# Forgetting-attention phase: where the statistics pass puts its discarded exponentials

A Trainium2 kernel in raw Bass, reviewed for correctness before it was run.

## The reference

~~~python
import jax, jax.numpy as jnp
from jax import lax
import numpy as np
D_MODEL = 1024
BATCH = 1
SEQ = 2048
DEPTH = 2
CHUNK = 64
D_MIX = D_MODEL
N_GROUPS = 4
GROUP_W = D_MIX // N_GROUPS
HEAD_DIM = 64
N_HEADS_G = GROUP_W // HEAD_DIM
FOX_BLOCK = 128
SWA_WINDOW = 128
SWA_CHUNKS = SWA_WINDOW // CHUNK
SWA_KV_HEADS = 2
KV_W = SWA_KV_HEADS * HEAD_DIM
RWKV_LORA = 64
RWKV_PRE = 3 * GROUP_W + 2 * RWKV_LORA
CONV_WIDTH = 3
ROPE_THETA = 10000.0
EPS = 1e-6
RWKV_LN_EPS = 64e-5
IN_COLS = (GROUP_W, GROUP_W, GROUP_W, N_HEADS_G, GROUP_W,
           RWKV_PRE, GROUP_W,
           GROUP_W, KV_W, KV_W, GROUP_W,
           GROUP_W, GROUP_W, GROUP_W, GROUP_W)
D_IN = 3 * GROUP_W + N_HEADS_G + GROUP_W + RWKV_PRE + GROUP_W + GROUP_W + 2 * KV_W + GROUP_W + 4 * GROUP_W
kernel_name = "hybrid_fox_rwkv7_swa_shortconv_trunk"
def _split(t, sizes):
    idx = np.cumsum(np.array(sizes))[:-1].tolist()
    return jnp.split(t, idx, axis=-1)
def _rmsnorm(x, g):
    x32 = x.astype(jnp.float32)
    y = x32 * lax.rsqrt(jnp.mean(x32 * x32, axis=-1, keepdims=True) + EPS)
    return (y * g.astype(jnp.float32)).astype(x.dtype)
def _heads(t):
    B, S, W = t.shape
    return t.reshape(B, S, W // HEAD_DIM, HEAD_DIM)
def _rope(t, pos):
    half = t.shape[-1] // 2
    inv = ROPE_THETA ** (-jnp.arange(half, dtype=jnp.float32) / half)
    ang = pos.astype(jnp.float32)[:, None] * inv[None, :]
    cos = jnp.cos(ang)[None, :, None, :].astype(t.dtype)
    sin = jnp.sin(ang)[None, :, None, :].astype(t.dtype)
    t1, t2 = t[..., :half], t[..., half:]
    return jnp.concatenate([t1 * cos - t2 * sin, t2 * cos + t1 * sin], axis=-1)
def _fox_attention(q, k, v, f_logit, b_f, q_norm, k_norm):
    B, S, H, Dh = q.shape
    q = _rmsnorm(q, q_norm)
    k = _rmsnorm(k, k_norm)
    log_f = jax.nn.log_sigmoid((f_logit + b_f).astype(jnp.float32))
    Ft = jnp.cumsum(log_f, axis=1).transpose(0, 2, 1)
    nb = S // FOX_BLOCK
    qb = q.reshape(B, nb, FOX_BLOCK, H, Dh).transpose(1, 0, 2, 3, 4)
    Fb = Ft.reshape(B, H, nb, FOX_BLOCK).transpose(2, 0, 1, 3)
    scale = Dh ** -0.5
    kpos = jnp.arange(S)
    def block(args):
        i, qi, Fi = args
        s = jnp.einsum("bqhd,bkhd->bhqk", qi, k, preferred_element_type=jnp.float32) * scale
        s = s + Fi[..., :, None] - Ft[:, :, None, :]
        qpos = i * FOX_BLOCK + jnp.arange(FOX_BLOCK)
        s = jnp.where(kpos[None, :] <= qpos[:, None], s, -jnp.inf)
        p = jax.nn.softmax(s, axis=-1)
        return jnp.einsum("bhqk,bkhd->bqhd", p.astype(v.dtype), v)
    out = lax.map(block, (jnp.arange(nb), qb, Fb))
    return out.transpose(1, 0, 2, 3, 4).reshape(B, S, H * Dh)
def _rwkv7_time_mix(pre, mu, w0, w_up, a0, a_up, k_k, k_a, r_k, ln_g, ln_b):
    B, S, _ = pre.shape
    f32 = jnp.float32
    shifted = jnp.pad(pre, ((0, 0), (1, 0), (0, 0)))[:, :-1]
    xs = pre + (shifted - pre) * mu
    r, k, v, wd, ad = _split(xs, (GROUP_W, GROUP_W, GROUP_W, RWKV_LORA, RWKV_LORA))
    w = (w0 + jnp.tanh(wd) @ w_up).astype(f32)
    decay = jnp.exp(-jnp.exp(-jax.nn.softplus(-w) - 0.5))
    a = jax.nn.sigmoid((a0 + ad @ a_up).astype(f32))
    kk = _heads(k.astype(f32) * k_k.astype(f32))
    kk = kk / jnp.maximum(jnp.sqrt(jnp.sum(kk * kk, axis=-1, keepdims=True)), 1e-12)
    k_eff = k.astype(f32) * (1.0 + (a - 1.0) * k_a.astype(f32))
    r_h, w_h, k_h, v_h, a_h = (_heads(t) for t in (r.astype(f32), decay, k_eff, v.astype(f32), a))
    def step(state, inp):
        r_t, w_t, k_t, v_t, kk_t, a_t = inp
        sa = jnp.einsum("bhvk,bhk->bhv", state, -kk_t)
        state = (state * w_t[:, :, None, :] + sa[..., None] * (kk_t * a_t)[:, :, None, :]
                 + v_t[..., None] * k_t[:, :, None, :])
        return state, jnp.einsum("bhvk,bhk->bhv", state, r_t)
    seq = tuple(jnp.moveaxis(t, 1, 0) for t in (r_h, w_h, k_h, v_h, kk, a_h))
    state0 = jnp.zeros((B, N_HEADS_G, HEAD_DIM, HEAD_DIM), f32)
    _, y = lax.scan(step, state0, seq)
    y = jnp.moveaxis(y, 0, 1)
    mean = jnp.mean(y, axis=-1, keepdims=True)
    var = jnp.mean((y - mean) ** 2, axis=-1, keepdims=True)
    y = ((y - mean) * lax.rsqrt(var + RWKV_LN_EPS)).reshape(B, S, GROUP_W)
    y = y * ln_g.astype(f32) + ln_b.astype(f32)
    bonus = jnp.sum(r_h * k_h * r_k.astype(f32), axis=-1, keepdims=True) * v_h
    y = y + bonus.reshape(B, S, GROUP_W)
    return y.astype(pre.dtype)
def _swa_attention(q, k, v, sinks, q_norm, k_norm, pos):
    q = _rope(_rmsnorm(q, q_norm), pos)
    k = _rope(_rmsnorm(k, k_norm), pos)
    B, S, Hq, Dh = q.shape
    Hkv = k.shape[2]
    G = Hq // Hkv
    nc = S // CHUNK
    qc = q.reshape(B, nc, CHUNK, Hkv, G, Dh)
    def band(t):
        tc = t.reshape(B, nc, CHUNK, Hkv, Dh)
        padded = jnp.pad(tc, ((0, 0), (SWA_CHUNKS - 1, 0), (0, 0), (0, 0), (0, 0)))
        return jnp.concatenate([padded[:, j:j + nc] for j in range(SWA_CHUNKS)], axis=2)
    kb, vb = band(k), band(v)
    s = jnp.einsum("bcqhgd,bckhd->bchgqk", qc, kb, preferred_element_type=jnp.float32) * (Dh ** -0.5)
    key_chunk = (jnp.arange(nc)[:, None] - (SWA_CHUNKS - 1)
                 + jnp.arange(SWA_CHUNKS * CHUNK)[None, :] // CHUNK)
    s = jnp.where((key_chunk >= 0)[None, :, None, None, None, :], s, -jnp.inf)
    sink = jnp.broadcast_to(sinks.astype(jnp.float32).reshape(1, 1, Hkv, G, 1, 1), s.shape[:-1] + (1,))
    p = jax.nn.softmax(jnp.concatenate([s, sink], axis=-1), axis=-1)[..., :-1]
    out = jnp.einsum("bchgqk,bckhd->bcqhgd", p.astype(v.dtype), vb)
    return out.reshape(B, S, Hq * Dh)
def _short_conv(b_gate, c_gate, x_in, conv_w):
    u = c_gate * x_in
    y = lax.conv_general_dilated(u, conv_w[:, None, :], window_strides=(1,),
                                 padding=[(CONV_WIDTH - 1, 0)],
                                 dimension_numbers=("NWC", "WIO", "NWC"),
                                 feature_group_count=GROUP_W)
    return b_gate * y
def _hybrid_layer(x, pos, norm_g, w_in, fox_b_f, fox_q_norm, fox_k_norm, rwkv_mu, rwkv_w0,
                  rwkv_w_up, rwkv_a0, rwkv_a_up, rwkv_k_k, rwkv_k_a, rwkv_r_k, rwkv_ln_g,
                  rwkv_ln_b, swa_sinks, swa_q_norm, swa_k_norm, conv_w, w_out):
    B, S, _ = x.shape
    h = _rmsnorm(x, norm_g)
    proj = h @ w_in
    (fq, fk, fv, ff, fg, r_pre, rg, sq, sk, sv, sg, cb, cc, cx, cg) = _split(proj, IN_COLS)
    y_fox = _fox_attention(_heads(fq), _heads(fk), _heads(fv), ff, fox_b_f, fox_q_norm, fox_k_norm)
    y_rwkv = _rwkv7_time_mix(r_pre, rwkv_mu, rwkv_w0, rwkv_w_up, rwkv_a0, rwkv_a_up,
                             rwkv_k_k, rwkv_k_a, rwkv_r_k, rwkv_ln_g, rwkv_ln_b)
    y_swa = _swa_attention(_heads(sq), _heads(sk), _heads(sv), swa_sinks, swa_q_norm, swa_k_norm, pos)
    y_conv = _short_conv(cb, cc, cx, conv_w)
    mixed = jnp.concatenate([y_fox * jax.nn.silu(fg), y_rwkv * jax.nn.silu(rg),
                             y_swa * jax.nn.silu(sg), y_conv * jax.nn.silu(cg)], axis=-1)
    return x + mixed @ w_out
def setup_inputs(seed: int = 0) -> dict:
    key = jax.random.key(seed)
    ks = jax.random.split(key, 24)
    f32 = jnp.float32
    L = DEPTH
    def nrm(k, shape, scale):
        return jax.random.normal(k, shape, f32) * scale
    return {
        "x": nrm(ks[0], (BATCH, SEQ, D_MODEL), 1.0),
        "norm_g": 1.0 + nrm(ks[1], (L, D_MODEL), 0.02),
        "w_in": nrm(ks[2], (L, D_MODEL, D_IN), D_MODEL ** -0.5),
        "fox_b_f": 2.0 + nrm(ks[3], (L, N_HEADS_G), 0.5),
        "fox_q_norm": 1.0 + nrm(ks[4], (L, HEAD_DIM), 0.02),
        "fox_k_norm": 1.0 + nrm(ks[5], (L, HEAD_DIM), 0.02),
        "rwkv_mu": jax.random.uniform(ks[6], (L, RWKV_PRE), f32),
        "rwkv_w0": -3.0 + nrm(ks[7], (L, GROUP_W), 0.5),
        "rwkv_w_up": nrm(ks[8], (L, RWKV_LORA, GROUP_W), 0.1 * RWKV_LORA ** -0.5),
        "rwkv_a0": nrm(ks[9], (L, GROUP_W), 0.1),
        "rwkv_a_up": nrm(ks[10], (L, RWKV_LORA, GROUP_W), 0.5 * RWKV_LORA ** -0.5),
        "rwkv_k_k": 0.85 + nrm(ks[11], (L, GROUP_W), 0.05),
        "rwkv_k_a": 1.0 + nrm(ks[12], (L, GROUP_W), 0.05),
        "rwkv_r_k": nrm(ks[13], (L, N_HEADS_G, HEAD_DIM), 0.1),
        "rwkv_ln_g": 1.0 + nrm(ks[14], (L, GROUP_W), 0.02),
        "rwkv_ln_b": nrm(ks[15], (L, GROUP_W), 0.02),
        "swa_sinks": nrm(ks[16], (L, N_HEADS_G), 0.5),
        "swa_q_norm": 1.0 + nrm(ks[17], (L, HEAD_DIM), 0.02),
        "swa_k_norm": 1.0 + nrm(ks[18], (L, HEAD_DIM), 0.02),
        "conv_w": nrm(ks[19], (L, CONV_WIDTH, GROUP_W), CONV_WIDTH ** -0.5),
        "w_out": nrm(ks[20], (L, D_MIX, D_MODEL), D_MIX ** -0.5),
    }
def reference(x, norm_g, w_in, fox_b_f, fox_q_norm, fox_k_norm, rwkv_mu, rwkv_w0, rwkv_w_up,
              rwkv_a0, rwkv_a_up, rwkv_k_k, rwkv_k_a, rwkv_r_k, rwkv_ln_g, rwkv_ln_b,
              swa_sinks, swa_q_norm, swa_k_norm, conv_w, w_out):
    pos = jnp.arange(x.shape[1])
    for l in range(DEPTH):
        x = _hybrid_layer(x, pos, norm_g[l], w_in[l], fox_b_f[l], fox_q_norm[l], fox_k_norm[l],
                          rwkv_mu[l], rwkv_w0[l], rwkv_w_up[l], rwkv_a0[l], rwkv_a_up[l],
                          rwkv_k_k[l], rwkv_k_a[l], rwkv_r_k[l], rwkv_ln_g[l], rwkv_ln_b[l],
                          swa_sinks[l], swa_q_norm[l], swa_k_norm[l], conv_w[l], w_out[l])
    return x
_drawn_inputs = setup_inputs
def setup_inputs(seed=0):
    import zlib
    import numpy as np
    out = dict(_drawn_inputs(seed))
    spreads = {}
    factors = {'fox_q_norm': 8.0,
     'fox_k_norm': 8.0,
     'rwkv_w_up': 8.0,
     'rwkv_a0': 3.029,
     'rwkv_k_k': 4.39,
     'rwkv_ln_g': 7.222,
     'rwkv_ln_b': 6.724,
     'swa_sinks': 8.0,
     'swa_q_norm': 8.0,
     'swa_k_norm': 8.0}
    for name, (base, spread) in spreads.items():
        noise = np.random.default_rng([zlib.crc32(name.encode()), seed]).standard_normal(out[name].shape)
        drawn = base * np.exp(spread * noise) if base else spread * noise
        out[name] = __import__('jax').numpy.asarray(drawn.astype(out[name].dtype))
    for name, factor in factors.items():
        out[name] = (out[name] * factor).astype(out[name].dtype)
    return out
~~~

## The kernel before

This version failed with a data race:

~~~text
RaceCondition: Single-core race (core 0)
WRITE(fx_junk) without proper synchronization with prior op WRITE(fx_junk) which is Activation instruction #507, but this WRITE is only synchronized with Activation instructions through #506.
Prior Instruction I-6974 : ACT Activation wait:S[fx_m_rdy]>=1 out=[dt.bfloat16@fx_junk_set:[[512, 128], [1, 128]], dt.float32@fx_ls0_set:[[128, 128], [1, 1]]] in=[dt.float32@fx_SS0_set:[[512, 128], [1, 128]], dt.float32@fx_nm0_set:[[128, 128], [1, 1]], 1, 0] func=ActivationFunctionType.Exp  update:S[fx_x_done]++1
Current Instruction I-6976 : ACT Activation wait:S[fx_m_rdy]>=2 out=[dt.bfloat16@fx_junk_set:[[512, 128], [1, 128]], dt.float32@fx_ls0_set+64:[[128, 128], [1, 1]]] in=[dt.float32@fx_SS1_set:[[512, 128], [1, 128]], dt.float32@fx_nm0_set+64:[[128, 128], [1, 1]], 1, 0] func=ActivationFunctionType.Exp  update:S[fx_x_done]++1
~~~

Parts that the change does not touch are left out, as marked.

~~~python
import concourse.bass as bass
from concourse import mybir
from contextlib import ExitStack
import numpy as np
F32 = mybir.dt.float32
F32R = mybir.dt.float32r
BF16 = mybir.dt.bfloat16
ALU = mybir.AluOpType
ACT = mybir.ActivationFunctionType
AX = mybir.AxisListType
L, T, DM = 2, 2048, 1024
GW, HD, NH = 256, 64, 4
DIN = 3972
KC = DM // 128
TB = 512
NB = T // TB
NT = T // 128
PAD = 64
CH = 64
R_FQ, R_FK, R_FV, R_FF, R_FG = 0, 256, 512, 768, 772
R_PRE, R_RG, R_SQ, R_SK, R_SV, R_SG = 1028, 1924, 2180, 2436, 2564, 2692
R_CB, R_CC, R_CX, R_CG = 2948, 3204, 3460, 3716
C_NG, C_MU, C_W0, C_A0, C_KK, C_KA, C_RK, C_LG, C_LB = 0, 8, 15, 17, 19, 21, 23, 25, 27
C_GN, C_CW, C_SINK, C_BF, NPAR = 29, 36, 42, 46, 47
C_GATHER = 1152
C_SPREAD = C_GATHER + 7 * 14
NCONST = C_SPREAD + 7 * 128
EPS, LN_EPS = 1e-6, 64e-5
CDEC = -0.5 * float(np.exp(-0.5))
class Phase:
# ... lines 31 to 37 left out
    def sb(self, n, shape, dt=F32):
        return self.ctx.enter_context(self.nc.sbuf_tensor(f"{self.name}_{n}", shape, dt))
    def ps(self, n, shape, dt=F32):
        return self.ctx.enter_context(self.nc.psum_tensor(f"{self.name}_{n}", shape, dt))
    def sem(self, n):
        self.sems.append(self.nc.alloc_semaphore(f"{self.name}_{n}"))
# ... lines 44 to 47 left out
def phase_transpose(nc, consts, source, target, projT=None):
    with ExitStack() as ctx:
        to_channels = projT is not None
        P = Phase(nc, ctx, "lx" if to_channels else "sx")
# ... lines 52 to 118 left out
class Projector:
# ... lines 120 to 150 left out
    def pe_tile(self, pe, q, m=128):
        M = self.nc.tensor.matmul
# ... lines 153 to 180 left out
def phase_project(nc, l, xT, w_in, par, consts, projT, h_hi, h_lo):
    with ExitStack() as ctx:
        P = Phase(nc, ctx, "pj")
        pars = P.sb("pars", [128, NPAR])
        ones = P.sb("ones", [128, 128])
        NX, XB = 4, 256
# ... lines 187 to 192 left out
        J = Projector(P, nc, l, w_in, h_hi, h_lo, projT)
        block = ctx.enter_context(nc.Block())
        HK = KC // 2
        NBX = T // XB
# ... lines 197 to 219 left out
        def _(act):
            A = nc.scalar.activation
# ... lines 222 to 228 left out
            for i in range(NBX):
# ... lines 230 to 234 left out
                act.drain()
                A(rst[:], rst[:], ACT.Exp, scale=-0.5).then_inc(s["r_rdy"], 1)
                for c in (0, HK):
                    act.wait_ge(s["h_rdy"], 1)
# ... lines 239 to 290 left out
        def _(v):
            V = nc.vector
# ... lines 293 to 315 left out
PREP_FILL = (("th", 16), ("lora", 24), ("ssk", 20), ("bs", 36))
SCAN_FILL = (("tok", 6), ("mk", 4), ("s3", 5), ("s4", 5), ("s5", 7), ("s6", 6), ("s7", 7), ("s8", 6), ("s9", 7), ("wz", 7), ("g", 8), ("c0", 8), ("c1", 20))
# ... lines 318 to 324 left out
def phase_rwkv_prep(nc, l, projT, par, lora, consts, rw, pend, w_in, h_hi, h_lo):
    with ExitStack() as ctx:
        P = Phase(nc, ctx, "rp")
        two = range(2)
        PB = 256
        NU = T // PB
# ... lines 331 to 344 left out
        J = Projector(P, nc, l, w_in, h_hi, h_lo, projT)
# ... lines 346 to 389 left out
        def _(v):
            V = nc.vector
# ... lines 392 to 454 left out
        def _(act):
            A = nc.scalar.activation
            C = nc.scalar.copy
# ... lines 458 to 461 left out
            def body(i, q, row, follows):
# ... lines 463 to 470 left out
                for p in two:
                    A(lw[:, p, :], pw[:, p, :], ACT.Tanh, bias=half[:, C_W0 + p:C_W0 + p + 1], scale=0.5)
                for p in two:
                    ins = A(ta2[:, p, :], pa[:, p, :], ACT.Tanh, bias=half[:, C_A0 + p:C_A0 + p + 1], scale=0.5)
                ins.then_inc(s["t_rdy"], 1)
                evac("lora")
                act.wait_ge(s["cum_rdy"], 1)
                act.sem_inc(s["cum_rdy"], -1)
                A(pi[:], cum[:], ACT.Exp, scale=-1.0)
                A(pq[:], cmp_[:], ACT.Exp)
                A(pp[:], cum[:], ACT.Exp).then_inc(s["exp_rdy"], 1)
                act.wait_ge(s["mx_rdy"], 1)
                act.sem_inc(s["mx_rdy"], -1)
                A(nrm, nrm, ACT.Ln)
                act.drain()
                A(nrm, nrm, ACT.Exp, scale=-0.5).then_inc(s["nrm_rdy"], 1)
                if follows is not None:
                    J.act_split(act, 1 - q)
# ... lines 489 to 498 left out
        def _(pe):
            M = nc.tensor.matmul
# ... lines 501 to 528 left out
def phase_rwkv_scan(nc, l, rw, pend, consts, masks, mixT, w_in, projT, h_hi, h_lo):
    with ExitStack() as ctx:
        P = Phase(nc, ctx, "rs")
# ... lines 532 to 546 left out
        S = P.sb("S", [64, 2, NH, 64])
        yst = P.sb("yst", [64, NH, 128])
        bk = P.ps("bk", [128, 6, 512])
        J = Projector(P, nc, l, w_in, h_hi, h_lo, projT)
# ... lines 551 to 604 left out
        def _(pe):
# ... lines 606 to 608 left out
            def body(t, row, e):
# ... lines 610 to 616 left out
                for h in range(NH):
                    N_ = M(bank(0)[:, h, :], a_[:, h, 0, :], b_[:, h, :], start=True, stop=True)
                N_.then_inc(s["n_rdy"], 1)
                for h in range(NH):
                    N_ = M(two12[:, h], b_[:, h, :], a_[:, h], start=True, stop=True)
# ... lines 622 to 627 left out
                for h in range(NH):
                    Tr(bk[:, 4, h * 64:(h + 1) * 64], k_[:, h, :], ident[0:64, 0:64])
                    N_ = Tr(bk[:, 4, 256 + h * 64:256 + (h + 1) * 64], v_[:, h, :], ident[0:64, 0:64])
# ... lines 631 to 634 left out
                for h in range(NH):
                    N_ = M(bank(0)[:, h, :], Dt[:, h, :], D[:, h, :], start=True, stop=True)
# ... lines 637 to 639 left out
                for h in range(NH):
                    N_ = M(bank(3)[:, h, :], D[:, h, :], Dt[:, h, :], start=True, stop=True)
# ... lines 642 to 644 left out
                for h in range(NH):
                    N_ = M(two45[:, h], k_[:, h, :], a_[:, h], start=True, stop=True)
# ... lines 647 to 652 left out
                for h in range(NH):
                    N_ = M(bank(0)[:, h, :], px[:, h, 0, :], p2[:, h, :], start=True, stop=True)
                N_.then_inc(s["s3a"], 1)
                for h in range(NH):
                    N_ = M(two12[:, h], p2[:, h, :], px[:, h], start=True, stop=True)
# ... lines 658 to 663 left out
                for h in range(NH):
                    N_ = M(bank(3)[:, h, :], p4t[:, h, :], p4[:, h, :], start=True, stop=True)
# ... lines 666 to 668 left out
                for h in range(NH):
                    N_ = M(bank(0)[:, h, :], p4[:, h, :], x1[:, h, :], start=True, stop=True)
# ... lines 671 to 674 left out
                for h in range(NH):
                    N_ = M(bank(4, 64)[:, h, :], ak[:, h, 0, :], vm[:, h, :], start=True, stop=True)
# ... lines 677 to 681 left out
                for h in range(NH):
                    N_ = M(bank(1)[:, h, :], p8[:, h, :], x1[:, h, :], start=True, stop=True)
                N_.then_inc(s["s5"], 1)
                fill("s5")
                for xr, sa, sd, xa, yd, E, sx, f1, f2 in (("x4", "s6a", "s6d", "x4_a", "y_d", E1, "s7", "s6", "s7"), ("x5", "s8a", "s8d", "x5_a", "y2_d", E2, "s9", "s8", "s9")):
                    pe.wait_ge(s[xr], 1)
                    pe.sem_inc(s[xr], -1)
                    for h in range(NH):
                        N_ = Tr(bank(2)[:, h, :], x1[:, h, :], ident[:])
                    N_.then_inc(s[sa], 1)
                    for h in range(NH):
                        N_ = M(bank(3)[:, h, :], E[:, h, :], x1[:, h, :], start=True, stop=True)
# ... lines 694 to 699 left out
                    for h in range(NH):
                        N_ = M(bank(1)[:, h, :], xn[:, h, :], yy[:, h, :], start=True, stop=True)
# ... lines 702 to 707 left out
                for h in range(NH):
                    N_ = M(bank(2)[:, h, :], x1[:, h, :], aq[:, h, :], start=True, stop=True)
# ... lines 710 to 715 left out
                for h in range(NH):
                    N_ = M(bk[0:64, 1, h * 128:(h + 1) * 128], wz[:, h, 0:64], arb[:, h, :], start=True, stop=True)
# ... lines 718 to 721 left out
                for h in range(NH):
# ... lines 723 to 725 left out
                    N_ = M(o, gt[:, h, 0, :], S[:, 0, h, :], start=False, stop=True)
# ... lines 727 to 730 left out
                for h in range(NH):
# ... lines 732 to 735 left out
                    N_ = M(o[:, 64:128], S[:, 1, h, :], m1[:, h, 64:128], start=False, stop=True)
                N_.then_inc(s["y_m"], 1)
                for h in range(NH):
# ... lines 739 to 741 left out
                    N_ = M(o, gt[:, h, 1, :], S[:, 1, h, :], start=False, stop=True)
# ... lines 743 to 748 left out
        def _(v):
            v.wait_ge(s["c_in"], 48)
            V = nc.vector
# ... lines 752 to 813 left out
        def _(act):
# ... lines 815 to 818 left out
            C = nc.scalar.copy
# ... lines 820 to 877 left out
def phase_head_norm(nc, l, projT, par, consts, rope, fa):
    with ExitStack() as ctx:
        P = Phase(nc, ctx, "hn")
        tiles = [(r * 128, False) for r in range(4)] + [(R_SQ + r * 128, True) for r in range(3)]
        NX, NR = len(tiles), 2 * len(tiles)
# ... lines 883 to 918 left out
        def _(act):
            A = nc.scalar.activation
            for j in range(NX):
# ... lines 922 to 926 left out
                if j == 1:
                    act.wait_ge(s["z_rdy"], 1)
                    act.sem_inc(s["z_rdy"], -1)
                    A(g[:], g[:], ACT.Exp, scale=-1.0)
                    act.drain()
                    A(g[:], g[:], ACT.Ln, bias=1.0).then_inc(s["e_rdy"], 1)
            act.wait_ge(s["cum_rdy"], 1)
            act.sem_inc(s["cum_rdy"], -1)
# ... lines 935 to 938 left out
            act.drain()
            A(rs[:], rs[:], ACT.Exp, scale=-0.5).then_inc(s["r_rdy"], 1)
        @block.tensor
        def _(pe):
            M = nc.tensor.matmul
            for q in range(2):
                pe.sem_inc(sq_free[q], 1)
            pe.wait_ge(s["c_in"], 64)
            for j in range(NX):
                pe.wait_ge(sq_rdy[j % 2], 1)
                pe.sem_inc(sq_rdy[j % 2], -1)
                for c in range(0, T, TB):
                    ins = M(bk[0][0:NR, c:c + TB], gather[:, j, :], sq[j % 2][:, c:c + TB], start=(j == 0), stop=(j == NX - 1))
                ins.then_inc(sq_free[j % 2], 1)
            pe.drain().then_inc(s["ss_rdy"], 1)
            pe.wait_ge(s["r_rdy"], 1)
            pe.sem_inc(s["r_rdy"], -1)
            for n, (j, turn) in enumerate(steps):
                pe.wait_ge(s["bk_free"], 1)
                pe.sem_inc(s["bk_free"], -1)
                for c in range(0, T, TB):
                    if turn:
                        ins = M(bk[n % 2][:, c:c + TB], perm[:], x[j][:, c:c + TB], start=True, stop=True)
                    else:
                        ins = M(bk[n % 2][:, c:c + TB], spread[:, j, :], rs[:, c:c + TB], start=True, stop=True)
                ins.then_inc(s["bk_rdy"], 1)
        @block.vector
        def _(v):
            V = nc.vector
            v.wait_ge(s["f_in"], 16)
            v.sem_inc(s["f_in"], -16)
            v.wait_ge(s["c_in"], 64)
            V.tensor_scalar(f[:], f[:], pars[0:4, C_BF:C_BF + 1], None, ALU.add)
            v.drain()
            V.scalar_tensor_tensor(g[:], f[:], -1.0, f[:], ALU.mult, ALU.max).then_inc(s["z_rdy"], 1)
            V.tensor_copy(gsc[:], pars[:, C_GN:C_GN + 7])
            v.drain()
            for c in (0, 4):
                V.tensor_scalar(gsc[:, c:c + 2], gsc[:, c:c + 2], HD ** -0.5, None, ALU.mult)
            V.memset(one[:], 1.0)
            V.memset(F4[:, 2:4, :], 1.0)
            v.wait_ge(s["e_rdy"], 1)
            v.sem_inc(s["e_rdy"], -1)
            V.scalar_tensor_tensor(f[:], f[:], 0.0, g[:], ALU.min, ALU.subtract)
            v.drain()
            V.tensor_tensor_scan(g[:], one[:], f[:], 0.0, ALU.mult, ALU.add).then_inc(s["cum_rdy"], 1)
            v.wait_ge(s["fhi_rdy"], 1)
            v.sem_inc(s["fhi_rdy"], -1)
            V.scalar_tensor_tensor(F4[:, 1, :], g[:], -1.0, F4[:, 0, :], ALU.mult, ALU.subtract).then_inc(s["F_rdy"], 1)
            v.wait_ge(s["ss_rdy"], 1)
            v.sem_inc(s["ss_rdy"], -1)
            V.tensor_scalar(rs[:], bk[0][0:NR, :], 1.0 / HD, EPS, ALU.mult, ALU.add).then_inc(s["v_rdy"], 1)
            v.drain().then_inc(s["bk_free"], 2)
            for n, (j, turn) in enumerate(steps):
                v.wait_ge(s["bk_rdy"], 1)
                v.sem_inc(s["bk_rdy"], -1)
                if turn:
                    if j == 4:
                        v.wait_ge(s["rope_in"], 16)
                        v.sem_inc(s["rope_in"], -16)
                    v.drain()
                    V.tensor_tensor(sw[:], bk[n % 2][:], cs[:, 1, :], ALU.mult).then_inc(s["bk_free"], 1)
                    V.tensor_tensor(x[j][:], x[j][:], cs[:, 0, :], ALU.mult)
                    v.drain()
                    V.tensor_tensor(x[j][:], x[j][:], sw[:], ALU.add).then_inc(s["o_rdy"], 1)
                else:
                    V.scalar_tensor_tensor(x[j][:], x[j][:], gsc[:, j:j + 1], bk[n % 2][:], ALU.mult, ALU.mult).then_inc(s["bk_free"], 1)
                    if not tiles[j][1]:
                        v.drain().then_inc(s["o_rdy"], 1)
def phase_fox(nc, l, projT, fa, consts, mixT):
    with ExitStack() as ctx:
        P = Phase(nc, ctx, "fx")
        two = range(2)
        NQ, QT = T // TB, TB // 128
        KX = HD + 4
        ident, cm = P.sb("ident", [128, 128]), P.sb("cm", [128, 128])
        identb, cmb = P.sb("identb", [128, 128], BF16), P.sb("cmb", [128, 128], BF16)
        rq, rk = ([P.sb(f"{n}{h}", [HD, T]) for h in two] for n in ("rq", "rk"))
        rv = P.sb("rv", [128, T])
        Q1, K1 = ([[P.sb(f"{n}{p}{h}", [128, T], F32R) for h in two] for p in two] for n in ("qa", "ka"))
        Q2, K2 = ([[P.sb(f"{n}{p}{h}", [KX, T], F32R) for h in two] for p in two] for n in ("qb", "kb"))
        vs = [P.sb(f"vs{p}", [128, NT, 128]) for p in two]
        NP = 3
        prob = [P.sb(f"prob{q}", [128, 2, TB]) for q in range(NP)]
        junk = P.sb("junk", [128, TB], BF16)
        nm, ls = ([P.sb(f"{n}{p}", [128, 2, NT, NQ]) for p in two] for n in ("nm", "ls"))
        dd, ee = P.sb("dd", [128, 2, QT, NQ]), P.sb("ee", [128, 2, QT, NQ])
        mx, sm, nl = (P.sb(n, [128, 2 * QT, 1]) for n in ("mx", "sm", "nl"))
        LS = P.sb("LS", [128, 2 * QT, KX])
        yo = P.sb("yo", [128, 2, TB])
        SS = [P.ps(f"SS{q}", [128, TB]) for q in two]
        ST = [P.ps(f"ST{q}", [128, 2, TB]) for q in two]
        O, LT = P.ps("O", [128, TB]), P.ps("LT", [128, TB])
        names = ("c_in", "c_rdy", "a_split", "d_split", "p_split", "s_rdy", "m_rdy", "x_done", "d_rdy", "e_rdy", "sum_rdy", "ln_rdy", "nl_rdy", "lse_rdy",
                 "lt_rdy", "lt_free", "l_rdy", "v_rdy", "t_rdy", "p_rdy", "pv_done", "o_free", "yo_rdy", "yo_st")
        s = {n: P.sem(n) for n in names}
        raw_in = [P.sem(f"raw_in{b}") for b in range(NQ)]
        block = ctx.enter_context(nc.Block())
        stat = [(Q, t, c, h) for Q in range(NQ) for t in range(QT * Q, QT * Q + QT) for c in range(Q + 1) for h in two]
        main = [(Q, j) for Q in range(NQ) for j in range(QT * Q + QT)]
        NS, NM = len(stat), len(main)
        LEAD = 40
        def width(t, c):
            return min(TB, (t + 1) * 128 - c * TB)
        def plan():
            order, pending, done = [], [], [0, 0]
            def put(*e):
                order.append(e)
                for w in [w for w in pending if w[0] <= len(order)]:
                    pending.remove(w)
                    put(*w[1])
            def stats(p, upto):
                while done[p] < min(upto, NS):
                    n = done[p]
                    Q = stat[n][0]
                    if n == 0 or stat[n - 1][0] != Q:
                        put("v", p, Q)
                    put("s", p, n)
                    done[p] += 1
                    if p == 0 and Q + 1 < NQ and n == 3 + stat.index((Q, QT * Q, 0, 0)):
                        put("r", 0, Q + 1)
                    if done[p] == NS or stat[done[p]][0] != Q:
                        at = len(order)
                        pending.extend((at + w, (k, p, Q)) for k, w in (("x", 2), ("y", 5), ("z", 8), ("l", 12)))
            put("r", 0, 0)
            stats(0, LEAD)
            for p in two:
                for n, (Q, j) in enumerate(main):
                    while any(w[1] == ("l", p, Q) for w in pending):
                        put(*pending.pop(0)[1])
                    put("m", p, n)
                    stats(p, LEAD + 2 * (n + 1))
                    if p == 0 and n >= 6 and n % 3 == 0 and n < 6 + 3 * NQ:
                        put("r", 1, (n - 6) // 3)
                    if p == 0 and n >= NM - LEAD // 2:
                        stats(1, 2 * (n + 1) - 2 * NM + LEAD)
            return order
        order = plan()
        lt_n = {}
        for k, p, x in order:
            for h in (two if k == "l" else (0,) if k == "v" else ()):
                lt_n[k, p, x, h] = len(lt_n) + 1
        @block.sync
        def _(sp):
            sp.dma_start(ident[:], consts[:, 0:128]).then_inc(s["c_in"], 16)
            sp.dma_start(cm[:], consts[:, 1024:1152]).then_inc(s["c_in"], 16)
            for p in two:
                for b in range(NQ):
                    cols, tok = slice(b * TB, (b + 1) * TB), slice(PAD + b * TB, PAD + (b + 1) * TB)
                    if p:
                        sp.wait_ge(s["a_split"], b + 1)
                        sp.wait_ge(s["d_split"], b + 1)
                        sp.wait_ge(s["p_split"], b + 1)
                        sp.wait_ge(s["lt_rdy"], lt_n["v", 0, b, 0])
                    for h in two:
                        r = (2 * p + h) * HD
                        sp.dma_start(rq[h][:, cols], projT[R_FQ + r:R_FQ + r + HD, tok]).then_inc(raw_in[b], 16)
                        sp.dma_start(rk[h][:, cols], projT[R_FK + r:R_FK + r + HD, tok]).then_inc(raw_in[b], 16)
                        sp.dma_start(K2[p][h][HD:KX, cols].bitcast(F32), fa[4 * (2 * p + h):4 * (2 * p + h) + 4, cols]).then_inc(raw_in[b], 16)
                    sp.dma_start(rv[:, cols], projT[R_FV + 2 * p * HD:R_FV + 2 * p * HD + 128, tok]).then_inc(raw_in[b], 16)
            for p in two:
                for Q in range(NQ):
                    cols = slice(Q * TB, (Q + 1) * TB)
                    sp.wait_ge(s["yo_rdy"], p * NQ + Q + 1)
                    sp.dma_start(mixT[2 * p * HD:2 * p * HD + 128, cols], yo[:, Q % 2]).then_inc(s["yo_st"], 16)
            sp.wait_ge(s["yo_st"], 16 * 2 * NQ)
        @block.gpsimd
        def _(pool):
            G = nc.gpsimd
# ... lines 1108 to 1129 left out
        def _(pe):
            M, Tr = nc.tensor.matmul, nc.tensor.transpose
            pe.wait_ge(s["c_in"], 32)
            pe.wait_ge(s["c_rdy"], 2)
            ns = nt = nl_ = no = 0
            late = None
            def values(p, n, i):
# ... lines 1137 to 1144 left out
            for k, p, x in order:
# ... lines 1146 to 1154 left out
                if k == "s":
                    Q, t, c, h = stat[x]
                    w = width(t, c)
                    a, b = slice(t * 128, (t + 1) * 128), slice(c * TB, c * TB + w)
                    if ns > 1:
                        pe.wait_ge(s["x_done"], ns - 1)
                    M(SS[ns % 2][:, 0:w], Q1[p][h][:, a], K1[p][h][:, b], start=True, stop=False)
                    ins = M(SS[ns % 2][:, 0:w], Q2[p][h][0:HD + 2, a], K2[p][h][0:HD + 2, b], start=False, stop=(c < Q))
                    if c == Q:
                        ins = M(SS[ns % 2][:, w - 128:w], identb[:], cmb[:], start=False, stop=True)
                    ins.then_inc(s["s_rdy"], 1)
                    ns += 1
                if k == "l":
                    nl_ += 1
# ... lines 1169 to 1191 left out
                    if late is not None:
                        values(*late)
                    late = (p, x, nt)
                    nt += 1
            values(*late)
        @block.vector
        def _(v):
            V = nc.vector
            v.wait_ge(s["c_in"], 32)
            V.tensor_copy(identb[:], ident[:])
            V.tensor_copy(cmb[:], cm[:])
            v.drain().then_inc(s["c_rdy"], 1)
            ns = nr = nz = 0
            late = None
            def out(p, Q):
                v.wait_ge(s["pv_done"], p * NM + main.index((Q, QT * Q + QT - 1)) + 1)
                if p * NQ + Q > 1:
                    v.wait_ge(s["yo_st"], 16 * (p * NQ + Q - 1))
                v.drain()
                V.tensor_copy(yo[:, Q % 2], O[:]).then_inc(s["o_free"], 1)
                v.drain().then_inc(s["yo_rdy"], 1)
            for k, p, x in order:
                if k == "r":
                    nr += 1
                    c = slice(x * TB, (x + 1) * TB)
                    v.wait_ge(s["a_split"], nr)
                    for h in two:
                        V.tensor_tensor(Q1[p][h][HD:128, c], rq[h][:, c], Q1[p][h][0:HD, c].bitcast(F32), ALU.subtract)
                        ins = V.tensor_tensor(K2[p][h][0:HD, c], rk[h][:, c], K1[p][h][0:HD, c].bitcast(F32), ALU.subtract)
                    ins.then_inc(s["d_split"], 1)
                if k == "v":
                    v.wait_ge(s["lt_rdy"], lt_n[k, p, x, 0])
                    V.tensor_copy(vs[p][:, QT * x:QT * x + QT, :], LT[:].rearrange("p (j c) -> p j c", j=QT)).then_inc(s["lt_free"], 1)
                    v.drain().then_inc(s["v_rdy"], 1)
                if k == "s":
                    Q, t, c, h = stat[x]
                    v.wait_ge(s["s_rdy"], ns + 1)
                    V.tensor_reduce(nm[p][:, h, t, c:c + 1], SS[ns % 2][:, 0:width(t, c)], AX.X, ALU.max, negate=True).then_inc(s["m_rdy"], 1)
                    ns += 1
                if k == "x":
                    n4 = nm[p][:, :, QT * x:QT * x + QT, 0:x + 1]
                    v.drain()
                    V.tensor_reduce(mx[:].rearrange("p (h t) o -> p h (t o)", h=2), n4, AX.X, ALU.min)
                    v.drain()
                    V.tensor_tensor(dd[:, :, :, 0:x + 1], n4, mx[:].rearrange("p (h t) o -> p h t o", h=2).to_broadcast([128, 2, QT, x + 1]), ALU.subtract).then_inc(s["d_rdy"], 1)
                if k == "y":
                    v.wait_ge(s["e_rdy"], nz + 1)
                    V.tensor_tensor(ee[:, :, :, 0:x + 1], ee[:, :, :, 0:x + 1], ls[p][:, :, QT * x:QT * x + QT, 0:x + 1], ALU.mult)
                    v.drain()
                    V.tensor_reduce(sm[:].rearrange("p (h t) o -> p h (t o)", h=2), ee[:, :, :, 0:x + 1], AX.X, ALU.add).then_inc(s["sum_rdy"], 1)
                if k == "z":
                    v.wait_ge(s["ln_rdy"], nz + 1)
                    if nz:
                        v.wait_ge(s["lse_rdy"], nz)
                    nz += 1
                    V.tensor_tensor(nl[:], mx[:], sm[:], ALU.subtract).then_inc(s["nl_rdy"], 1)
                if k == "l":
                    for h in two:
                        v.wait_ge(s["lt_rdy"], lt_n[k, p, x, h])
                        ins = V.tensor_copy(Q2[p][h][HD:KX, x * TB:(x + 1) * TB], LT[HD:KX, :])
                        ins.then_inc(s["lt_free"], 1)
                    v.drain().then_inc(s["l_rdy"], 1)
                if k == "m":
                    if late is not None:
                        out(*late)
                    late = (p, main[x][0]) if main[x][1] == QT * main[x][0] + QT - 1 else None
            out(*late)
        @block.scalar
        def _(act):
            A, C = nc.scalar.activation, nc.scalar.copy
            nc.scalar.preload_act_table_set("natural_log_exp_and_others")
            ns = nt = nz = 0
            for k, p, x in order:
                if k == "r":
                    c = slice(x * TB, (x + 1) * TB)
                    act.wait_ge(raw_in[x], 112 * (p + 1))
                    for h in two:
                        A(Q1[p][h][0:HD, c], rq[h][:, c], ACT.Copy)
                        A(K1[p][h][0:HD, c], rk[h][:, c], ACT.Copy)
                        A(K1[p][h][HD:128, c], rk[h][:, c], ACT.Copy)
                    act.drain().then_inc(s["a_split"], 1)
                if k == "s":
                    Q, t, c, h = stat[x]
                    act.wait_ge(s["m_rdy"], ns + 1)
                    A(junk[:, 0:width(t, c)], SS[ns % 2][:, 0:width(t, c)], ACT.Exp, bias=nm[p][:, h, t, c:c + 1], accum_out=ls[p][:, h, t, c:c + 1]).then_inc(s["x_done"], 1)
                    ns += 1
                if k == "x":
                    nz += 1
                    act.wait_ge(s["d_rdy"], nz)
                    A(ee[:, :, :, 0:x + 1], dd[:, :, :, 0:x + 1], ACT.Exp, scale=-1.0)
                    act.drain().then_inc(s["e_rdy"], 1)
                if k == "y":
                    act.wait_ge(s["sum_rdy"], nz)
                    A(sm[:], sm[:], ACT.Ln).then_inc(s["ln_rdy"], 1)
                if k == "m":
                    Q, j = main[x]
                    lo = max(0, j - QT * Q) * 128
                    act.wait_ge(s["t_rdy"], nt + 1)
                    if nt >= NP:
                        act.wait_ge(s["pv_done"], nt - NP + 1)
                    A(prob[nt % NP][:, :, lo:TB], ST[nt % 2][:, :, lo:TB], ACT.Exp).then_inc(s["p_rdy"], 1)
                    nt += 1
def phase_swa(nc, l, projT, par, consts, masks, mixT, w_out, wo_hi, wo_lo):
    with ExitStack() as ctx:
        P = Phase(nc, ctx, "sw")
        KW = 192
        ident, pars = P.sb("ident", [128, 128]), P.sb("pars", [128, NPAR])
        mks = P.sb("mks", [128, 2, KW])
        cur = P.sb("cur", [128, KW])
        two = range(2)
        q, k, vc = ([P.sb(f"{n}{e}", [64, w, c]) for e in two] for n, w, c in (("q", NH, 128), ("k", 2, KW), ("vc", 2, KW)))
        va, vb = [P.sb(f"va{e}", [128, 2, HD]) for e in two], [P.sb(f"vb{e}", [64, 2, HD]) for e in two]
        sc, pb = ([P.sb(f"{n}{e}", [128, NH, KW]) for e in two] for n in ("sc", "pb"))
        mx, nm, es, ls = ([P.sb(f"{n}{e}", [128, NH]) for e in two] for n in ("mx", "nm", "es", "ls"))
        pa_t, pb_t = P.sb("pa_t", [128, NH, 128]), P.sb("pb_t", [64, NH, 128])
        on, yo = [P.sb(f"on{e}", [128, NH * HD]) for e in two], [P.sb(f"yo{e}", [128, 2, 128]) for e in two]
        raw = [P.sb(f"raw{e}", [128, TB]) for e in two]
        S = P.ps("S", [128, 2, 512])
        TA, TB_, O, V_, OT = P.ps("TA", [128, 512]), P.ps("TB", [64, 512]), P.ps("O", [128, 512]), P.ps("V", [128, 512]), P.ps("OT", [128, 512])
        names = ("c_in", "s_rdy", "s_free", "v_tr", "v_ev", "m_rdy", "p_rdy", "t_rdy", "tt_rdy", "ta_d", "tb_a", "o_rdy", "on_rdy", "ot_rdy", "ot_free")
        s = {n: P.sem(n) for n in names}
        s_in, in_free, yo_rdy, yo_st, raw_in, raw_free = ([P.sem(f"{n}{e}") for e in two] for n in ("in", "in_free", "yo_rdy", "yo_st", "raw_in", "raw_free"))
        block = ctx.enter_context(nc.Block())
        assert KC == NT // 2
        def loop(eng, first, body):
            first()
            body(0, 0, True, before=False)
            body(1, 1, True)
            with eng.Fori(1, NT // 2 - 1) as i:
                body(i * 2, 0, True)
                body(i * 2 + 1, 1, True)
            body(NT - 2, 0, True)
            body(NT - 1, 1, False)
        @block.sync
        def _(sp):
            sp.dma_start(ident[:], consts[:, 0:128]).then_inc(s["c_in"], 16)
            sp.dma_start(pars[:], lay(par, l)).then_inc(s["c_in"], 16)
            sp.dma_start(mks[:], masks[:, 768:768 + 2 * KW].rearrange("p (k t) -> p k t", k=2)).then_inc(s["c_in"], 16)
            def load(t, e):
                sp.wait_ge(in_free[e], 1)
                sp.sem_inc(in_free[e], -1)
                sp.dma_start(q[e][:], projT[R_SQ:R_SQ + GW, bass.ds(t * 128 + PAD, 128)].rearrange("(h c) t -> c h t", c=64)).then_inc(s_in[e], 16)
                sp.dma_start(k[e][:], projT[R_SK:R_SK + 128, bass.ds(t * 128 + (PAD - CH), KW)].rearrange("(h c) t -> c h t", c=64)).then_inc(s_in[e], 16)
                sp.dma_start(vc[e][:], projT[R_SV:R_SV + 128, bass.ds(t * 128 + (PAD - CH), KW)].rearrange("(h c) t -> c h t", c=64)).then_inc(s_in[e], 16)
            def store(t, e):
                sp.wait_ge(yo_rdy[e], 1)
                sp.sem_inc(yo_rdy[e], -1)
                sp.dma_start(mixT[2 * GW:3 * GW, bass.ds(t * 128, 128)].rearrange("(k p) t -> p k t", p=128), yo[e][:]).then_inc(yo_st[e], 16)
            def weights(k, q):
                sp.wait_ge(raw_free[q], 1)
                sp.sem_inc(raw_free[q], -1)
                sp.dma_start(raw[q][:], lay(w_out, l)[bass.ds(k * 128, 128), q * TB:(q + 1) * TB]).then_inc(raw_in[q], 16)
            load(0, 0)
            load(1, 1)
            with sp.Fori(0, NT // 2 - 1) as i:
                for e in two:
                    load(i * 2 + (2 + e), e)
                    weights(i, e)
                    store(i * 2 + e, e)
            for e in two:
                weights(KC - 1, e)
                store(NT - 2 + e, e)
            for e in two:
                sp.wait_ge(yo_st[e], 16)
        @block.gpsimd
        def _(pool):
            for q in two:
                pool.sem_inc(raw_free[q], 1)
            with pool.Fori(0, KC) as k:
# ... lines 1361 to 1422 left out
        def _(v):
            V = nc.vector
# ... lines 1425 to 1431 left out
            def maxima(e):
# ... lines 1433 to 1441 left out
                v.drain()
                V.tensor_scalar(nm[e][:], mx[e][:], -1.0, None, ALU.mult)
                V.tensor_tensor(es[e][:], sink, mx[e][:], ALU.subtract)
                v.drain().then_inc(s["m_rdy"], 1)
# ... lines 1446 to 1450 left out
            def body(t, e, nxt, before=True):
                v.wait_ge(s["t_rdy"], 1)
                v.sem_inc(s["t_rdy"], -1)
                V.tensor_copy(pa_t[:], TA[:].rearrange("p (h q) -> p h q", h=NH)).then_inc(s["ta_d"], 1)
                V.tensor_tensor(ls[e][:], ls[e][:], es[e][:], ALU.add)
                v.drain()
                V.reciprocal(ls[e][:], ls[e][:])
                v.drain()
                if nxt:
# ... lines 1460 to 1462 left out
                V.tensor_tensor(on[e][:].rearrange("p (h c) -> p h c", h=NH), O[:, 0:NH * HD].rearrange("p (h c) -> p h c", h=NH),
                                ls[e][:].rearrange("p (h o) -> p h o", o=1).to_broadcast([128, NH, HD]), ALU.mult).then_inc(s["on_rdy"], 1)
            loop(v, lambda: maxima(0), body)
        @block.scalar
        def _(act):
            A = nc.scalar.activation
# ... lines 1469 to 1478 left out
            def exps(e):
                act.wait_ge(s["m_rdy"], 1)
                act.sem_inc(s["m_rdy"], -1)
                A(es[e][:], es[e][:], ACT.Exp)
                for h in range(NH):
                    A(pb[e][:, h, :], sc[e][:, h, :], ACT.Exp, bias=nm[e][:, h:h + 1], accum_out=ls[e][:, h:h + 1])
                act.drain().then_inc(s["p_rdy"], 1)
            def body(t, e, nxt, before=True):
# ... lines 1487 to 1495 left out
def phase_out(nc, l, projT, rw, par, consts, mixT, xT, wo_hi, wo_lo):
    with ExitStack() as ctx:
        P = Phase(nc, ctx, "ou")
# ... lines 1499 to 1508 left out
        NA = 4
# ... lines 1510 to 1565 left out
        def _(act):
            A = nc.scalar.activation
            def gates():
# ... lines 1569 to 1574 left out
                act.drain()
                A(sq[:], sq[:], ACT.Exp, scale=-0.5).then_inc(s["r_rdy"], 1)
            act.sem_inc(s["g_free"], 1)
            gates()
# ... lines 1579 to 1602 left out
        def _(pe):
            M = nc.tensor.matmul
# ... lines 1605 to 1644 left out
        def _(v):
            V = nc.vector
# ... lines 1647 to 1720 left out
def hybrid_trunk(nc, x, w_in, w_out, par, lora, consts, masks, rope, out, layers=L, debug=None):
    def dram(n, shape):
        return nc.dram_tensor(n, shape, F32, kind="ExternalOutput" if debug else "Internal").ap()
# ... lines 1724 to 1727 left out
    with nc.Fori(0, layers) as l:
        with nc.sbuf_tensor("h_hi", [128, KC, T], F32R) as h_hi, nc.sbuf_tensor("h_lo", [128, KC, T], F32R) as h_lo:
# ... lines 1730 to 1734 left out
        with nc.sbuf_tensor("wo_hi", [128, KC, DM], F32R) as wo_hi, nc.sbuf_tensor("wo_lo", [128, KC, DM], F32R) as wo_lo:
# ... lines 1736 to 1738 left out
def constants():
# ... lines 1740 to 1742 left out
    reset = np.tile(np.where(np.arange(TB) % CH == 0, 0.0, 1.0), (128, 1))
# ... lines 1744 to 1762 left out
    rope = np.concatenate([np.tile(np.concatenate([cos, cos]), (2, 1)), np.tile(np.concatenate([-sin, sin]), (2, 1))], 1)
# ... lines 1764 to 1776 left out
LAYERS, DEBUG = L, None
def kernel(**inputs):
# ... lines 1779 to 1788 left out
    args = [nc.dram_tensor(n, v.shape, F32, kind="ExternalInput").ap() for n, v in feeds.items()]
    args.append(nc.dram_tensor("out", (T, DM), F32, kind="ExternalOutput").ap())
# ... lines 1791 to 1794 left out
~~~

## The change

The statistics pass of `phase_fox` needs only the row sums of exp(score − block max), which the ScalarE activation delivers through `accum_out`; the elementwise result is thrown away. This version removes the shared SBUF scratch tile `junk` and lets each activation write its exponentials back over the score tile `SS[ns % 2]` that it has just read. The two PSUM score banks already pass from TensorE to VectorE to ScalarE and back under semaphores, so the discarded result is covered by that handshake. It also frees 1 KiB of SBUF per partition.

~~~diff
--- before.py
+++ after.py
@@ -1019,9 +1019,8 @@
         Q2, K2 = ([[P.sb(f"{n}{p}{h}", [KX, T], F32R) for h in two] for p in two] for n in ("qb", "kb"))
         vs = [P.sb(f"vs{p}", [128, NT, 128]) for p in two]
         NP = 3
         prob = [P.sb(f"prob{q}", [128, 2, TB]) for q in range(NP)]
-        junk = P.sb("junk", [128, TB], BF16)
         nm, ls = ([P.sb(f"{n}{p}", [128, 2, NT, NQ]) for p in two] for n in ("nm", "ls"))
         dd, ee = P.sb("dd", [128, 2, QT, NQ]), P.sb("ee", [128, 2, QT, NQ])
         mx, sm, nl = (P.sb(n, [128, 2 * QT, 1]) for n in ("mx", "sm", "nl"))
         LS = P.sb("LS", [128, 2 * QT, KX])
@@ -1272,9 +1271,9 @@
                     act.drain().then_inc(s["a_split"], 1)
                 if k == "s":
                     Q, t, c, h = stat[x]
                     act.wait_ge(s["m_rdy"], ns + 1)
-                    A(junk[:, 0:width(t, c)], SS[ns % 2][:, 0:width(t, c)], ACT.Exp, bias=nm[p][:, h, t, c:c + 1], accum_out=ls[p][:, h, t, c:c + 1]).then_inc(s["x_done"], 1)
+                    A(SS[ns % 2][:, 0:width(t, c)], SS[ns % 2][:, 0:width(t, c)], ACT.Exp, bias=nm[p][:, h, t, c:c + 1], accum_out=ls[p][:, h, t, c:c + 1]).then_inc(s["x_done"], 1)
                     ns += 1
                 if k == "x":
                     nz += 1
                     act.wait_ge(s["d_rdy"], nz)
~~~

## The check

The check is the build for the chip, then a run in the instruction-level simulator with its race detector on. The run must end, and the outputs must be finite and agree with the reference within bounds. The ways it can end:

A. it passes
B. a data race: two accesses to the same memory (SBUF, PSUM or DRAM) that nothing orders, a PSUM bank conflict among them
C. a semaphore race: a wait that different increments can meet, or an increment or clear that is not ordered with a wait and can change what the wait sees
D. deadlock or hang: instructions wait on each other for ever, whether the build finds the cycle, the simulator stops, or the run times out
E. NaN or inf turns up in an output or on the way
F. wrong values: finite, but they differ from the reference by more than the check allows
G. a read of memory that was never written or still holds another tile's data, or an access out of bounds
H. the build refuses the kernel: no space, an operand or instruction that the hardware rules do not allow, or a check of the builder such as low-precision accumulation
I. the chip stops the program with an error

## The review, before the run

**The old fault.** Consecutive statistics activations all wrote `junk`, and ScalarE waited on nothing that followed its own previous activation. The target now alternates, so the question is whether activation n+2 is ordered after activation n on the same bank.

**SS[0], SS[1].**
- TensorE runs `if ns > 1: pe.wait_ge(s["x_done"], ns - 1)`. For statistic n+2 that is `x_done >= n+1`, so activation n has completed.
- Its last matmul raises `s_rdy`. VectorE waits `s_rdy >= ns + 1`, reduces, and raises `m_rdy` on the reduce itself. ScalarE waits `m_rdy >= ns + 1`.
- The chain ACT n → PE n+2 → DVE n+2 → ACT n+2 closes the write-after-write.
- The in-place write of n against VectorE's read of n is ordered by `m_rdy`. TensorE's overwrite against ScalarE's write is ordered by `x_done`.
- First trips: n=0 and n=1 use different banks and need no wait; n=2 waits for 1.
- No reader needs the scores after the activation. VectorE has already taken the max, and the main pass recomputes scores in `ST`.

**PSUM rules.** SS takes 2 banks, ST 4, O 1 and LT 1, which makes 8. Each SS tile is one whole bank, so ACT on one and PE or DVE on the other do not collide. The output is fp32, and the Trainium skill's "PSUM — Partial Sum Buffer" page allows ScalarE 4-byte writes. Input and output patterns are identical, so the in-place operation is elementwise safe. The next group begins with `start=True`, so the written-bits left in the bank do not matter.

**Partial stop.** For c == Q only the last 128 columns receive `stop=True`. The same page says the flag has no observable effect, and the scan phase uses a similar partial close with `o[:, 64:128]`.

**ls and nm.** Each statistic has its own element. VectorE reads `ls` in "y" after `e_rdy`, raised by `act.drain()`, which follows all "s" entries of that Q in `order`.

**Rest of the phase.** The old run stopped at the second statistic, so the later code gets no credit from it.
- dd, ee, mx, sm, nl: VectorE drains in "x" and "y", and waits on `e_rdy`, `ln_rdy` and `lse_rdy` cover reuse.
- prob: three slots, `pv_done >= nt - NP + 1`; slot nt−3 has been consumed.
- raw_in: 7 DMAs × 16 = 112 per block and pass, matched by `112 * (p + 1)`. The second pass's loads wait on the splits and on `lt_rdy`.
- Plan: NS = 80, NM = 40. `r(0,3)` falls at statistic 27, inside LEAD = 40. Pass 0 statistics end at n = 19 and pass 1 begins at n = 20, after `r(1,3)` at n = 15. All compute engines walk the same `order`, and no wait cycle was found in the visible code.
- SP blocks on pass-1 loads before its first store. The last of them needs `v(0,3)`, near main step 4. The first `yo` reuse is at Q = 2, so no deadlock follows.

**Numerics.** The accumulated sum no longer sits beside a bf16 result. Exponents are at most zero after the bias, `ls` is at least about 1, and Ln receives a positive sum.

**Least trusted place.** `v.wait_ge(s["yo_st"], 16 * (p * NQ + Q - 1))` waits for all but the latest store, while two stores on one semaphore may be in flight. At index 2 the wait is for 16, and either store 0 or store 1 could supply it. The skill's "DMA: Bandwidth & Descriptors" page warns about exactly this sharing. Both stores come from SP in order, so the simulator probably meets the wait with the right store, but a strict detector could object. The omitted Pool and PE `values` code is the other unknown.

**Build.** One SBUF tile fewer, and no remaining reference to `junk` in the lines shown.

Chances: A 64, B 13, C 7, D 4, E 2, F 4, G 2, H 3, I 1.

Forecast: A

## The result

The version failed with a semaphore race.

~~~text
SemaphoreRace: DVE (I-6717) waits for semaphore $123 fx_yo_st >= 16, which can be met by SP (I-4897) (incremented it to 16) and also by SP (I-4899) (incremented it to 32): on hardware the wait may pass after either.
~~~

## The repair

A later version passed the same check. Against the failing version:

~~~diff
--- before.py
+++ after.py
@@ -1023,21 +1023,22 @@
         nm, ls = ([P.sb(f"{n}{p}", [128, 2, NT, NQ]) for p in two] for n in ("nm", "ls"))
         dd, ee = P.sb("dd", [128, 2, QT, NQ]), P.sb("ee", [128, 2, QT, NQ])
         mx, sm, nl = (P.sb(n, [128, 2 * QT, 1]) for n in ("mx", "sm", "nl"))
         LS = P.sb("LS", [128, 2 * QT, KX])
         yo = P.sb("yo", [128, 2, TB])
         SS = [P.ps(f"SS{q}", [128, TB]) for q in two]
         ST = [P.ps(f"ST{q}", [128, 2, TB]) for q in two]
         O, LT = P.ps("O", [128, TB]), P.ps("LT", [128, TB])
         names = ("c_in", "c_rdy", "a_split", "d_split", "p_split", "s_rdy", "m_rdy", "x_done", "d_rdy", "e_rdy", "sum_rdy", "ln_rdy", "nl_rdy", "lse_rdy",
-                 "lt_rdy", "lt_free", "l_rdy", "v_rdy", "t_rdy", "p_rdy", "pv_done", "o_free", "yo_rdy", "yo_st")
+                 "lt_rdy", "lt_free", "l_rdy", "v_rdy", "t_rdy", "p_rdy", "pv_done", "o_free", "yo_rdy")
         s = {n: P.sem(n) for n in names}
         raw_in = [P.sem(f"raw_in{b}") for b in range(NQ)]
+        yo_st = [P.sem(f"yo_st{q}") for q in two]
         block = ctx.enter_context(nc.Block())
         stat = [(Q, t, c, h) for Q in range(NQ) for t in range(QT * Q, QT * Q + QT) for c in range(Q + 1) for h in two]
         main = [(Q, j) for Q in range(NQ) for j in range(QT * Q + QT)]
         NS, NM = len(stat), len(main)
         LEAD = 40
         def width(t, c):
             return min(TB, (t + 1) * 128 - c * TB)
         def plan():
             order, pending, done = [], [], [0, 0]
@@ -1093,20 +1094,21 @@
                         r = (2 * p + h) * HD
                         sp.dma_start(rq[h][:, cols], projT[R_FQ + r:R_FQ + r + HD, tok]).then_inc(raw_in[b], 16)
                         sp.dma_start(rk[h][:, cols], projT[R_FK + r:R_FK + r + HD, tok]).then_inc(raw_in[b], 16)
                         sp.dma_start(K2[p][h][HD:KX, cols].bitcast(F32), fa[4 * (2 * p + h):4 * (2 * p + h) + 4, cols]).then_inc(raw_in[b], 16)
                     sp.dma_start(rv[:, cols], projT[R_FV + 2 * p * HD:R_FV + 2 * p * HD + 128, tok]).then_inc(raw_in[b], 16)
             for p in two:
                 for Q in range(NQ):
                     cols = slice(Q * TB, (Q + 1) * TB)
                     sp.wait_ge(s["yo_rdy"], p * NQ + Q + 1)
-                    sp.dma_start(mixT[2 * p * HD:2 * p * HD + 128, cols], yo[:, Q % 2]).then_inc(s["yo_st"], 16)
-            sp.wait_ge(s["yo_st"], 16 * 2 * NQ)
+                    sp.dma_start(mixT[2 * p * HD:2 * p * HD + 128, cols], yo[:, Q % 2]).then_inc(yo_st[Q % 2], 16)
+            for q in two:
+                sp.wait_ge(yo_st[q], 16 * NQ)
         @block.gpsimd
         def _(pool):
             G = nc.gpsimd
             G.memset(LS[:], 1.0)
             pool.drain()
             for p in two:
                 for h in two:
                     G.tensor_copy(Q2[p][h][HD:KX, :], LS[HD:KX, 0, 0:1].to_broadcast([KX - HD, T]))
             pool.drain().then_inc(s["c_rdy"], 1)
@@ -1199,19 +1201,19 @@
             v.wait_ge(s["c_in"], 32)
             V.tensor_copy(identb[:], ident[:])
             V.tensor_copy(cmb[:], cm[:])
             v.drain().then_inc(s["c_rdy"], 1)
             ns = nr = nz = 0
             late = None
             def out(p, Q):
                 v.wait_ge(s["pv_done"], p * NM + main.index((Q, QT * Q + QT - 1)) + 1)
                 if p * NQ + Q > 1:
-                    v.wait_ge(s["yo_st"], 16 * (p * NQ + Q - 1))
+                    v.wait_ge(yo_st[Q % 2], 16 * ((p * NQ + Q) // 2))
                 v.drain()
                 V.tensor_copy(yo[:, Q % 2], O[:]).then_inc(s["o_free"], 1)
                 v.drain().then_inc(s["yo_rdy"], 1)
             for k, p, x in order:
                 if k == "r":
                     nr += 1
                     c = slice(x * TB, (x + 1) * TB)
                     v.wait_ge(s["a_split"], nr)
                     for h in two:
~~~

## Why

**The fault.** Two stores in flight share one semaphore, and VectorE waits for a count that either of them can supply.

Number the output blocks k = p * NQ + Q, with NQ = 4, so k runs from 0 to 7. Block k uses the half `yo[:, Q % 2]`, which is half k % 2 because NQ is even. The lines are:

- VectorE, in `out`: `v.wait_ge(s["yo_st"], 16 * (p * NQ + Q - 1))`, taken when k > 1, then the copy into `yo`, then `yo_rdy`.
- SP: `sp.wait_ge(s["yo_rdy"], p * NQ + Q + 1)`, then the store with `.then_inc(s["yo_st"], 16)`.

SP waits only for `yo_rdy` between stores. It never waits for store k−1 before it issues store k.

**The order of events.**
1. `out` for k = 0 and k = 1 fills both halves without a `yo_st` wait and raises `yo_rdy` to 2.
2. SP can now issue store 0 and store 1. Nothing orders their completions.
3. `out` for k = 2 is about to overwrite half 0, so it needs store 0 to have finished. It waits for 16 * (2 − 1) = 16.

If early engine completions of store 1 fill the count, it reaches 16 while store 0 may still be reading half 0 on another engine. This is the message: `fx_yo_st >= 16` can be met by the SP instruction that incremented it to 16 and by the one that incremented it to 32. Only k = 2 waits for 16, so the reported wait is that block's. The two SP instructions are the first two increments, stores 0 and 1.

Later blocks repeat the pattern. `out` for k waits for k − 1 completions when k stores may have been issued, so the count does not say which one is missing.

**The repair.** Each half gets its own semaphore, `yo_st = [P.sem(f"yo_st{q}") for q in two]`, and the store increments `yo_st[Q % 2]`. The wait becomes `v.wait_ge(yo_st[Q % 2], 16 * ((p * NQ + Q) // 2))`.

Before block k, exactly k // 2 earlier stores have used that half: one for k = 2 and 3, two for k = 4 and 5, three for k = 6 and 7. The wait asks for all of them. Store k itself comes only after `out` for k raises `yo_rdy`, so no other increment can fill the count. At most one store per semaphore is in flight, since store k follows a wait for store k − 2.

This cures the fault. It restores the order between a store's read and the next write of the same half.

SP's final wait is adapted to `16 * NQ` on each semaphore: four stores of 16 make 64. The old final wait for 16 * 2 * NQ = 128 asked for every store and was already unambiguous. Removing the old name from `names` is bookkeeping.

**What has nothing to do with it.** The reviewed change, which writes the exponentials back into `SS[ns % 2]`, touches neither `yo` nor `yo_st`. The repair keeps that line and passes, so the in-place write stands. The faulty wait was already in the version before, whose run stopped first at the `fx_junk` race.

**Not settled.** The message does not show which trip of the layer loop it belongs to. No run shows store 1 actually overtaking store 0.

## On a chip

It could do harm: if store 1's early engine completions fill the count, VectorE may overwrite `yo[:, 0]` while store 0 is still reading it, and wrong columns land in `mixT`. This rests on the code and on the Trainium skill's "DMA: Bandwidth & Descriptors" page, which says DMAs from one engine need not complete in order and reports stale data when two in flight share a semaphore. How often it would strike here is not run; twelve main steps lie between filling block 1 and overwriting half 0, so store 0 may well have finished by then.

## The review in hindsight

The review found the line, the index and the number: "At index 2 the wait is for 16, and either store 0 or store 1 could supply it." That is the fault which the tool's message reports. It nevertheless forecast A and gave C only 7, below B at 13.

The step that went wrong is "Both stores come from SP in order, so the simulator probably meets the wait with the right store, but a strict detector could object." It let issue order stand in for completion order. The DMA page the review had just cited says completion is not first-in, first-out per issuing engine. It also judged the wait by the increment likely to arrive, although a wait that different increments can meet is itself the fault.

The code was enough to close the suspicion. SP's only wait between the two stores is on `yo_rdy`, and VectorE raises that to 2 before its first wait on `yo_st`. No line orders the completion of store 0 before that of store 1, so either can meet the wait, which is C.

The review's account of the `SS` banks was right: the chain through `x_done`, `s_rdy` and `m_rdy` orders the in-place writes, and the repaired version keeps them and passes. Its caution that the earlier run gave the later code no credit was also right.

## What to carry to other kernels

For every wait on a DMA semaphore, count the increments that may have been issued by then. If that number exceeds the awaited value and no wait orders the completions of those transfers, the wait names no particular transfer, even when one engine issues them all. Give each half of a double buffer its own semaphore and wait for every store issued on it so far. After a repair of an early stop, check the old lines further on, because the earlier run did not clear them.
